# A change to a kernel

A Trainium2 kernel in Tile. Each change is traced through the code before it is run; then its result is given, and at the end why.

## The inputs

From the reference program:

~~~python
D_MODEL = 1024
BATCH = 1
SEQ = 1024
DEPTH = 2
CTX_LEN = 256
GRID_W = 64
D_GROUP = D_MODEL // 4
HG_HEADS = 4
HG_DK = D_GROUP // HG_HEADS
HG_DV = D_GROUP // HG_HEADS
HG_CHUNK = 16
RET_HEADS = 4
RET_DK = D_GROUP // RET_HEADS
RET_DV = D_GROUP // RET_HEADS
RET_CHUNK = 64
ROPE_BASE = 10000.0
GDN_HEADS = 4
GDN_DK = D_GROUP // GDN_HEADS
GDN_DV = D_GROUP // GDN_HEADS
GDN_CHUNK = 64
CONV_K = 3
S5_GROUP = 16
S5_GROUPS = D_GROUP // S5_GROUP
S5_STATE = 64
D_FF = 4 * D_MODEL
N_MOD = 6
EPS = 1e-6
LB_FLOOR = 1e-30
IN_SIZES = (D_GROUP, D_GROUP, D_GROUP, 2 * D_GROUP,
            D_GROUP, D_GROUP, D_GROUP, D_GROUP,
            3 * D_GROUP, D_GROUP, 2 * GDN_HEADS, 2 * GDN_HEADS,
            D_GROUP)
D_IN = sum(IN_SIZES)
kernel_name = 'hybrid_parallel_heads_dit_block'
F32 = jnp.float32
_first_inputs = setup_inputs
_narrow_inputs = setup_inputs
~~~

The reference program's inputs, by name, type and shape:

~~~text
x: float32 [1, 1024, 1024]
c: float32 [1, 1024]
ctx: float32 [1, 256, 1024]
c_ctx: float32 [1024]
mod_w: float32 [2, 1024, 6144]
mod_b: float32 [2, 6144]
norm1_g: float32 [2, 1024]
norm2_g: float32 [2, 1024]
w_in: float32 [2, 1024, 3600]
hgrn_lb_logits: float32 [2, 2, 256]
hgrn_norm_g: float32 [2, 64]
ret_decay_logit: float32 [2, 2, 4]
gdn_conv_w: float32 [2, 3, 3, 768]
gdn_a_log: float32 [2, 2, 4]
gdn_dt_bias: float32 [2, 2, 4]
gdn_norm_g: float32 [2, 64]
s5_lam_re: float32 [2, 2, 16, 64]
s5_lam_im: float32 [2, 2, 16, 64]
s5_log_dt: float32 [2, 2, 16]
s5_b_re: float32 [2, 16, 64, 16]
s5_b_im: float32 [2, 16, 64, 16]
s5_c_re: float32 [2, 16, 16, 64]
s5_c_im: float32 [2, 16, 16, 64]
s5_d: float32 [2, 256]
s5_glu_w: float32 [2, 256, 256]
s5_glu_b: float32 [2, 256]
w_out: float32 [2, 1024, 1024]
mlp_w1: float32 [2, 1024, 4096]
mlp_w2: float32 [2, 4096, 1024]
final_norm_g: float32 [1024]
~~~

## The kernel

This version passes the check below. Parts that the changes do not touch are left out, as marked.

~~~python
import math
import numpy as np
import concourse.bass as bass
import concourse.tile as tile
from concourse import mybir
F32 = mybir.dt.float32
F32R = mybir.dt.float32r
AF = mybir.ActivationFunctionType
ALU = mybir.AluOpType
MULT, ADD, SUB = ALU.mult, ALU.add, ALU.subtract
L, D, T, TC, TL = 2, 1024, 1280, 256, 1024
EPS = 1e-6
def host_consts():
    f = np.float32
# ... lines 15 to 23 stand in the diff
    c['lmask'] = np.stack(lm, 1)
    rel = (np.arange(128)[None] - i[:, None]).astype(f)
    c['relp'] = np.stack([np.maximum(rel, 0), np.maximum(-rel, 0)], 1).astype(f)
    c['relm'] = np.stack([rel >= 0, rel <= 0], 1).astype(f)
    q = np.arange(128, dtype=f)
    c['qidx'] = np.broadcast_to(np.stack([q + 1, 128 - q])[None], (128, 2, 128)).astype(f).copy()
    c['kidx'] = np.stack([127 - q, q], 1).astype(f)
    half = 32
    inv = (10000.0 ** (-np.arange(half, dtype=np.float64) / half)).astype(f)
    ang = (np.arange(T, dtype=f)[:, None] * inv[None]).astype(np.float64)
    cos, sin = np.cos(ang).T, np.sin(ang).T
    c['rtab'] = np.stack([np.concatenate([cos, cos, cos, cos], 0), np.concatenate([-sin, sin, -sin, sin], 0)], 1)
    return {k: np.ascontiguousarray(v.astype(f)) for k, v in c.items()}
class K:
    pass
def bc(ap, shape):
    return ap.to_broadcast(shape)
def load_const(k, name):
    a = k.I[name]
    t = k.cpool.tile(list(a.shape), F32, name='c_' + name)
    k.nc.sync.dma_start(t, a)
    k.c[name] = t
    return t
def mx(k, name):
    tag, bufs = k.mxt
# ... lines 49 to 89 stand in the diff
    live = []
    for g in gens:
        live = [g] + live
        live = [x for x in live if next(x, live) is not live]
        yield
    while live:
        live = [x for x in live if next(x, live) is not live]
        yield
# ... lines 98 to 106 left out
Y2 = (slice(0, 64), slice(64, 128))
XY = ((0, 0), (1, 1), (0, 1), (1, 0))
def hgrn(k, l, need_ctx):
    nc = k.nc
    tp = k.tp
# ... lines 112 to 119 left out
    def products(key, query, other=0):
        z = QZ[zi[0] % 2]
        zi[0] += 1
        n, two, s = query.shape[1:]
        for y in range(2):
            nc.scalar.activation(z[Y2[y], y].rearrange('p (b two s) -> p b two s', two=two, s=s), query[Y2[y]], AF.Copy)
        ps = mx(k, 'hg_pa')
# ... lines 127 to 131 left out
        k.pace('hp', m)
        return ps.rearrange('p (b i) -> p b i', i=64)
    def stage1(sg):
        t0 = sg * 256
        full = need_ctx or sg > 0
        F = tp.tile([128, 2, 2, 256], F32, name='hg_f', tag='hg_f', bufs=1)
        nc.sync.dma_start(F.rearrange('p d k t -> p (d k) t'),
                          k.z[l][2:6, :, t0:t0 + 256].rearrange('k p t -> p k t'))
# ... lines 140 to 149 left out
        if full:
            q = tp.tile([128, 512], F32, name='hg_q', tag='hg_q', bufs=1)
            nc.sync.dma_start(q.rearrange('p (k t) -> p k t', k=2),
                              k.z[l][0:2, :, t0:t0 + 256].rearrange('k p t -> p k t'))
# ... lines 154 to 159 left out
            nc.vector.tensor_tensor(Q, bc(q[:, None, :], [128, 2, 512]), F.rearrange('p d k t -> p d (k t)'), op=MULT)
# ... lines 161 to 164 left out
            nc.vector.tensor_tensor(AD, ps, bc(k.c['dmask'][:, None, :], [128, 8, 64]), op=MULT)
        Tt = F.rearrange('p d k t -> p (d k t)')
        for li, s in enumerate((1, 2, 4, 8, 16, 32, 64)):
            nb = 256 // s
            if full:
                kp = tp.tile([128, 512], F32, name='hg_kp', tag='hg_kp', bufs=2)
                nc.scalar.activation(kp.rearrange('p (b two s) -> p b two s', two=2, s=s), pick(KK, s, 0, 512, 0), AF.Copy)
                ps = products(kp, pick(Q, s, 0, 512, 1), s // 64)
                if s < 64:
                    nc.vector.copy_predicated(AD, bc(k.c['lmask'].bitcast(mybir.dt.uint32)[:, li, None, :], [128, 8, 64]), ps)
                else:
                    for x in range(2):
                        nc.scalar.activation(A[Y2[x], :, 1 - x], ps[Y2[x]], AF.Copy)
# ... lines 178 to 180 left out
            t2 = Tt.rearrange('p (b two) -> p b two', two=2)
            nc.vector.tensor_tensor(Tn, t2[:, :, 0], t2[:, :, 1], op=MULT)
            kv4 = KK.rearrange('p d (b two s) -> p d b two s', two=2, s=s)
            sh = [128, nb, s]
            nc.gpsimd.tensor_tensor(kv4[:, 0, :, 0, :], kv4[:, 0, :, 0, :], bc(tv[:, 0, :, 1:2], sh), op=MULT)
            nc.gpsimd.tensor_tensor(kv4[:, 1, :, 1, :], kv4[:, 1, :, 1, :], bc(tv[:, 1, :, 0:1], sh), op=MULT)
            if full:
                qv4 = Q.rearrange('p d (b two s) -> p d b two s', two=2, s=s)
                nc.vector.tensor_tensor(qv4[:, 0, :, 1, :], qv4[:, 0, :, 1, :], bc(tv[:, 0, :, 0:1], sh), op=MULT)
                nc.vector.tensor_tensor(qv4[:, 1, :, 0, :], qv4[:, 1, :, 0, :], bc(tv[:, 1, :, 1:2], sh), op=MULT)
# ... lines 191 to 194 left out
        for c in range(2):
            ps = mx(k, 'hg_pt')
            for h2 in range(2):
                for d in range(2):
                    m = nc.tensor.transpose(ps[:, (h2 * 2 + d) * 128:(h2 * 2 + d) * 128 + 128],
                                            KK[:, d, h2 * 256 + c * 128:h2 * 256 + c * 128 + 128], k.c['ident'])
            k.pace('ht', m)
            kt = tp.tile([128, 2, 2, 2, 64], F32, name='hg_kt', tag='hg_kt', bufs=2)
            nc.scalar.activation(kt.rearrange('p k d y e -> p (k d y e)'), ps, AF.Copy)
            kts.append(kt)
        yield
        ps = mx(k, 'hg_pk')
# ... lines 207 to 214 left out
        k.pace('hk', m)
        nc.scalar.activation(SB[:, sg * 2:sg * 2 + 2].rearrange('p c k v -> p (c k v)'), ps[:, 256:512], AF.Copy)
# ... lines 217 to 229 left out
        ps = mx(k, 'hg_po')
# ... lines 231 to 242 left out
        k.pace('ho', m)
        OQ = OQs[sg] = tp.tile([128, 2, 2, 256], F32, name='hg_oq', tag='hg_oq', bufs=4)
        nc.scalar.activation(OQ[:, 0].rearrange('p k t -> p (k t)'), ps, AF.Copy)
        nc.vector.tensor_copy(OQ[:, 1].rearrange('p k t -> p (k t)'), Q[:, 1])
    def chain(c):
        p = bwd_next(c, 2, 10)
        if p is None:
            return
        for tl in range(2):
            nc.vector.scalar_tensor_tensor(SB[:, c, tl], SB[:, p, tl], CD[:, 1, tl, c:c + 1], SB[:, c, tl],
                                           op0=MULT, op1=ADD)
    def stage3(sg):
        O, Qb = OQs[sg][:, 0], OQs[sg][:, 1]
        ps = mx(k, 'hg_po').rearrange('p (k t) -> p k t', k=2)
# ... lines 257 to 262 left out
        k.pace('h3', m)
        nc.vector.tensor_tensor(O[:, :, :n * 128], O[:, :, :n * 128], ps[:, :, :n * 128], op=ADD)
        yield
        yield from gnorm(k, l, O, 6, sg, 256 * EPS, k.hgg[:, l:l + 1], 0)
# ... lines 267 to 271 left out
    for sg in range(1, 5):
# ... lines 273 to 275 left out
    yield from piped([stage3(sg) for sg in range(4, 0, -1)])
# ... lines 277 to 285 left out
    S = k.tp.tile([128, 10, 2, 2, 64], F32, name='rt_S', tag='rt_S')
# ... lines 287 to 320 left out
        kt = k.tp.tile([128, 2, 2, 256], F32, name='rt_kt', tag='rt_kt', bufs=1)
# ... lines 322 to 344 left out
        for tl in range(2):
# ... lines 346 to 386 left out
    yield from piped([stage1(sg) for sg in range(NS)])
    for c in range(9, 1, -1):
        chain(c, bwd_next(c, 2, 10), 1)
    yield from piped([stage2(sg) for sg in range(0 if need_ctx else 1, NS)])
def hg_params(k):
    nc = k.nc
    p = k.cpool
# ... lines 394 to 398 left out
    nc.vector.tensor_tensor(e, lg, bc(m[:, None, :], [128, 2, 4]), op=SUB)
# ... lines 400 to 402 left out
    nc.vector.tensor_tensor(e, e, bc(m[:, None, :], [128, 2, 4]), op=MULT)
# ... lines 404 to 416 left out
def ret_params(k):
    nc = k.nc
    p = k.cpool
# ... lines 420 to 431 left out
def ret_tables(k, l):
    nc = k.nc
    c = {}
    for n in ('relp', 'relm', 'qidx', 'kidx'):
        a = k.I[n]
        c[n] = k.tp.tile(list(a.shape), F32, name='c_' + n, tag=dict(relp='rt_xs', relm='rt_x', qidx='rt_x').get(n, 'rp_' + n),
# ... lines 438 to 444 left out
        for tl in range(2):
# ... lines 446 to 464 left out
def host_consts_gdn():
    f = np.float32
    c = {}
    k, p = np.arange(128)[:, None] % 64, np.arange(64)[None]
    c['gtri'] = np.stack([k <= p, k > p, k >= p, k < p, k >= 0 * p], 1).astype(f)
    j, i = np.arange(128)[:, None] % 64, np.arange(64)[None]
    c['gmask'] = np.stack([j <= i, j >= i], 1).astype(f)
    return {k: np.ascontiguousarray(v.astype(f)) for k, v in c.items()}
# ... lines 473 to 483 left out
def gdn_params(k):
    nc = k.nc
    p = k.cpool
# ... lines 487 to 497 left out
    k.gdg = p.tile([128, 2], F32, name='gdg5')
    nc.vector.tensor_scalar(k.gdg, t, 0.5, None, op0=MULT)
# ... lines 500 to 508 left out
def gdn_conv(k, l, need_ctx, kq, vp):
    nc = k.nc
    cv = lambda nm, i: (vp if i == 'v' else kq).tile([128, T], F32, name=nm, tag='gd_cv', bufs=3 if i == 'v' else k.ncv)
    gs = lambda nm, sh: k.gs.tile(sh, F32, name=nm, tag=nm, bufs=1)
    tk = lambda: kq.tile([128, 512], F32, name='gd_tk', tag='gd_tk', bufs=k.ntk)
    g = k.g
    row = {'q': 14, 'k': 16, 'v': 18}
    kv = k.kv[l]
    order = [(n, tl) for tl in range(2) for n in 'kq'] + [('v', 0), ('v', 1)]
    first = lambda nm: TC if nm == 'q' and not need_ctx else 0
    loaded = {}
    def load(i):
        if i < 6:
            nm, tl = order[i]
            t0 = first(nm)
            p, bufs = (vp, 1) if nm == 'v' else (kq, 2)
            x = loaded[nm, tl] = p.tile([128, T], F32, name='gd_xi', tag='gd_xi', bufs=bufs)
            nc.sync.dma_start(x[:, t0:], k.z[l][row[nm] + tl][:, t0:])
    load(0)
    def conv(nm, tl):
        t0 = first(nm)
# ... lines 530 to 533 left out
        nc.scalar.activation(y[:, t0:], x[:, t0:], AF.Copy, scale=w(1, 1))
        xl, yl = [t[:, TC:].rearrange('p (r w) -> p r w', w=64) for t in (x, y)]
        for a in range(3):
            for b in range(3):
# ... lines 538 to 543 left out
                if a == 1 and t0 == 0:
# ... lines 545 to 548 left out
        nc.scalar.activation(th[:, t0:], y[:, t0:], AF.Tanh, scale=0.5)
        nc.vector.scalar_tensor_tensor(y[:, t0:], th[:, t0:], 1.0, y[:, t0:], op0=ADD, op1=MULT)
        if nm != 'v':
            sq = cv('gd_x', nm)
            nc.scalar.activation(sq[:, t0:], y[:, t0:], AF.Square)
            nc.sync.dma_start(kv[t0 // 64:, :, 'kq'.index(nm) + 2, tl].rearrange('n p c -> p n c'),
                              y[:, t0:].rearrange('p (n c) -> p n c', c=64))
            return t0, y, sq
        return t0, y, None
    def tokens(nm, tl, y):
        t = cv('gd_x', nm)
        for c0 in (0, 4, 8):
            n = min(4, 10 - c0) * 128
            pt = mx(k, 'gd_pt')
            for c in range(0, n, 128):
                nc.tensor.transpose(pt[:, c:c + 128], y[:, c0 * 128 + c:c0 * 128 + c + 128], k.c['ident'])
            nc.scalar.activation(t[:, c0 * 128:c0 * 128 + n], pt[:, :n], AF.Copy)
        t = t.rearrange('p (n y c) -> p n y c', n=10, y=2)
# ... lines 567 to 575 stand in the diff
        for c in range(20):
            for r in Y2:
                nc.tensor.matmul(pk[r, c:c + 1], sq[r, c * 64:c * 64 + 64], k.c['gtri'][r, 4, 0:1], start=True, stop=True)
        nc.vector.tensor_scalar(ssk[:, tl], pk[:, 0:20], 4 * EPS, None, op0=ADD)
        nc.gpsimd.tensor_tensor(rk[:, tl], ssk[:, tl], k.mhalf[:, :20], op=ALU.pow)
# ... lines 581 to 592 stand in the diff
            na = 2 if c0 * 64 >= t0 else 1
            for i in range(4):
                c = slice((c0 + i) * 64, (c0 + i) * 64 + 64)
                for a in range(na):
                    for r in Y2:
                        nc.tensor.matmul(v[r, i, a], ky[r, c], (ky, qy)[a][r, c], start=True, stop=True)
            t = tk().rearrange('p (n a c) -> p n a c', n=4, a=2)
            nc.vector.tensor_tensor(t[:, :, 0], v[:, :, 0], bc(k.c['gtri'][:, None, 1], [128, 4, 64]), op=MULT)
            if na == 2:
                nc.scalar.activation(t[:, :, 1], v[:, :, 1], AF.Copy)
            for a in range(na):
                nc.sync.dma_start(k.kk[l][c0:c0 + 4, :, a, tl].rearrange('n p c -> p n c'), t[:, :, a])
        yield
    for tl in range(2):
# ... lines 607 to 609 left out
def gdn_stats(k, l):
    nc = k.nc
    g = k.g
    gs = lambda nm, sh: k.gs.tile(sh, F32, name=nm, tag=nm, bufs=1)
# ... lines 614 to 619 left out
    ST = gs('gd_st', [128, 4, 20, 2, 2])
    la, be, s1, s2 = (ST[:, i] for i in range(4))
    rk, ssk = g['rk'], g['ssk']
    rks = gs('gd_rks', [128, 20, 2, 2])
    ri = tmp('gd_ri', [128, 20, 2])
    def by_step(dst, src, d):
        if d == 0:
            nc.vector.tensor_copy(dst(slice(0, 20)), src(slice(0, 20)))
        else:
            for s in (slice(0, 4), slice(4, 20)):
                nc.vector.tensor_copy(dst(s), rev(src(s), 1))
    for d in range(2):
        by_step(lambda s: la[:, s, :, d], lambda s: AB[:, s, 0, :, d], d)
        by_step(lambda s: be[:, s, :, d], lambda s: AB[:, s, 1, :, d], d)
        by_step(lambda s: rks[:, s, :, d], lambda s: rk[:, :, s].rearrange('p h c -> p c h'), d)
    fl = lambda a: a.rearrange('p c h d -> p c (h d)')
    f2 = lambda a: a.rearrange('p c h d -> p (c h d)')
    nc.vector.tensor_tensor(fl(la), fl(la), bc(k.gdt[:, l, None, :], [128, 20, 4]), op=ADD)
# ... lines 638 to 642 left out
    nc.vector.tensor_tensor(fl(la), fl(la), bc(k.gna[:, l, None, :], [128, 20, 4]), op=MULT)
    nc.scalar.activation(f2(be), f2(be), AF.Tanh, scale=0.5)
    nc.vector.tensor_scalar(f2(be), f2(be), 0.5, 0.5, op0=MULT, op1=ADD)
    B2 = gs('gd_B2', [128, 20, 2, 2])
# ... lines 647 to 653 left out
    nc.vector.tensor_tensor(ri, rk.rearrange('p h c -> p c h'), ssk.rearrange('p h c -> p c h'), op=MULT)
    by_step(lambda s: s1[:, s, :, 1], lambda s: ri[:, s], 1)
    pg = mx(k, 'gd_g')
    pgv = pg[:, 0:320].rearrange('p (a c h d) -> p a c h d', a=4, c=20, h=2)
    for d in range(2):
        for a, m in enumerate(((0, 1, 4), (2, 3, 4))[d]):
            for r in Y2:
                nc.tensor.matmul(pgv[r, a, :, :, d], k.c['gtri'][r, m], la[r, :, :, d], start=True, stop=True)
    GE = gs('gd_ge3', [128, 3, 20, 2, 2])
    nc.scalar.activation(GE.rearrange('p a c h d -> p (a c h d)'), pg[:, 0:240], AF.Exp)
    Gp = gs('gd_gp', [128, 20, 2, 2])
    nc.vector.tensor_copy(f2(Gp), pg[:, 0:80])
    eg1 = gs('gd_eg1', [128, 20, 2, 2])
# ... lines 667 to 670 left out
    g.update(s1=s1, s2=s2, B2=B2, Gp=Gp, eg1=eg1, ekd=GE[:, 1], ctot=GE[:, 2])
def gdn_main(k, l, need_ctx, fp):
# ... lines 673 to 680 left out
    sc = lambda a, st: bc(a[:, st].rearrange('p h d -> p (h d)')[:, :, None], [128, 4, 64])
    Sst = []
    def front(b0):
        full = need_ctx or b0 >= 4
# ... lines 685 to 690 left out
        tiles = [(M, k.kk[l][:, :, 0])]
# ... lines 692 to 698 left out
        for d in range(2):
            E = early('gd_E', half, 2)
            ef = E.rearrange('p n h c -> p (n h c)')
            pG = mx(k, 'gd_pg')
            gp = bc(by_chunk(Gp, d)[:, :, :, None], half)
            nc.vector.tensor_tensor(E, bc(k.c['dmask'][:, None, None, :], half), gp, op=MULT)
            nc.tensor.matmul(pG, k.c['halves'], ef, start=True, stop=True)
# ... lines 706 to 713 left out
            nc.gpsimd.tensor_tensor(M[:, d], M[:, d], bc(by_chunk(B2, d)[:, :, :, None], half), op=MULT)
            if full:
                nc.vector.tensor_tensor(A[:, d], A[:, d], bc(k.c['gmask'][:, d, None, None], half), op=MULT)
# ... lines 717 to 719 left out
        blk = lambda y, b: (slice(64 * y + 32 * b, 64 * y + 32 * b + 32), slice(32 * b, 32 * b + 32), (2 * y + b) * 16)
# ... lines 721 to 729 left out
        for j in range(1, 31):
            sh = [nl, 31 - j, j]
            u = tmp[:nl, :(31 - j) * j].rearrange('p (r c) -> p r c', c=j)
            eng.tensor_tensor(u, bc(TL[:nl, j + 1:, j:j + 1], sh), bc(TL[:nl, j:j + 1, :j], sh), op=MULT)
# ... lines 734 to 751 left out
    def back(w):
        M, TT, XX = w['M'], w['TT'], w['XX']
        Yn = k.tp.tile([128, 2, BS, 2, 32], F32, name='gd_Yn', tag='gd_Yn', bufs=1)
        pY = mx(k, 'gd_py')
        v = pY.rearrange('p (d s h c) -> p d s h c', s=4, h=2, d=2)
        for s in range(BS):
            for h2 in range(2):
                for d in range(2):
                    for y in range(2):
                        lo, hi = slice(64 * y, 64 * y + 32), slice(64 * y + 32, 64 * y + 64)
                        rhs = TT[hi, 0, s, h2, 32:64] if d == 0 else XX[hi, s, h2]
                        nc.tensor.matmul(v[lo, d, s, h2], M[hi, d, s, h2, 0:32], rhs, start=True, stop=True)
        for y in range(2):
            lo = slice(64 * y, 64 * y + 32)
            nc.scalar.activation(Yn[lo].rearrange('p d s h c -> p (d s h c)'), pY[lo], AF.Copy)
        pZ = mx(k, 'gd_pz')
        v = pZ.rearrange('p (d s h c) -> p d s h c', s=4, h=2, d=2)
        for s in range(BS):
            for h2 in range(2):
                for d in range(2):
                    for y in range(2):
                        lo, hi = slice(64 * y, 64 * y + 32), slice(64 * y + 32, 64 * y + 64)
# ... lines 774 to 778 left out
        for y in range(2):
            lo, hi = slice(64 * y, 64 * y + 32), slice(64 * y + 32, 64 * y + 64)
            nc.scalar.activation(TT[lo, 0, :, :, 32:64], v[lo, 0], AF.Copy)
            nc.scalar.activation(TT[hi, 1, :, :, 0:32], v[hi, 1], AF.Copy)
    def step(st, i, w):
        full = need_ctx or st >= 4
        TT = w['TT']
        at = (i, BS - 1 - i)
# ... lines 787 to 791 left out
        s3 = lambda a: bc(a[:, st][:, :, :, None], [128, 2, 2, 64])
        S = Sst[-1] if st else None
# ... lines 794 to 798 left out
        if st:
# ... lines 800 to 804 left out
            k.pace('g1', m)
# ... lines 806 to 812 left out
        p2 = mc(k, 'gd_p2')
        u = p2[:, 0:256].rearrange('p (h d c) -> p h d c', h=2, d=2)
# ... lines 815 to 818 left out
        k.pace('g2', m)
# ... lines 820 to 823 left out
        if st < 19:
            v3 = p2[:, 256:512].rearrange('p (h d c) -> p h d c', h=2, d=2)
# ... lines 826 to 829 left out
            k.pace('g3', m)
# ... lines 831 to 838 left out
        if full:
# ... lines 840 to 849 left out
            k.pace('go', m)
            OE = tile_('gd_OE', [128, 2, 2, 64], 2)
            nc.scalar.activation(OE.rearrange('p h d c -> p (h d c)'), po[:, 0:256], AF.Copy)
            for d in range(2):
                c0 = chunk_of(st, d) * 64
                nc.sync.dma_start(k.og[l][d, :, :, c0:c0 + 64].rearrange('h p c -> p h c'), OE[:, :, d])
# ... lines 856 to 864 left out
            with k.tc.high_priority(offset=k.chainprio):
                step(b * BS + i, i, fr[b])
            yield
def gdn_out(k, l, need_ctx):
    nc = k.nc
    def out(sg):
        o = [k.tp.tile([128, 2, 256], F32, name='gd_o', tag='rt_x', bufs=3) for d in range(2)]
# ... lines 872 to 878 stand in the diff
    g = lambda n: np.asarray(inp[n])
    dup = lambda a: np.concatenate([a, a], 0)
    gp = lambda a: dup(a.transpose(3, 0, 1, 2))
    dt = np.broadcast_to(g('s5_log_dt')[..., None], (2, 2, 16, 64))
    o['s5base'] = np.stack([gp(g('s5_lam_re')), gp(g('s5_lam_im')), gp(dt)], 1)
    b = [dup(g(n).transpose(2, 0, 1, 3)) for n in ('s5_b_re', 's5_b_im')]
    c = [dup(g(n).transpose(3, 0, 1, 2)) for n in ('s5_c_re', 's5_c_im')]
# ... lines 886 to 889 left out
def s5_params(k):
    nc = k.nc
    p = k.cpool
# ... lines 893 to 900 left out
        return k.tp.tile([128, 64], F32, name=f'sb{n_[0]}', tag=f'sb{n_[0]}', bufs=1)
# ... lines 902 to 929 left out
    C3 = float(2 * np.pi - C1 - C2)
# ... lines 931 to 937 left out
        sg = 1.0 if i % 4 == 1 else -1.0
# ... lines 939 to 967 left out
    for n in (1, 2, 4):
        sh = [128, 64, n]
        ar, ai = bc(PR[:, :, n:n + 1], sh), bc(PI[:, :, n:n + 1], sh)
# ... lines 971 to 978 left out
    for i, (t, b, sg) in enumerate(((PR, PI, 1.0), (PI, PR, -1.0))):
# ... lines 980 to 1014 left out
    k.s5.update(d=dg[:, 0], hb=hb)
# ... lines 1016 to 1021 left out
def s5_tables(k, l):
# ... lines 1023 to 1026 left out
    for qi in range(4):
        q4 = slice(4 * qi, 4 * qi + 4)
# ... lines 1029 to 1045 left out
        for d in range(2):
            f_r, f_i = bc(fr[:, d, :, None], sh), bc(fi[:, d, :, None], sh)
# ... lines 1048 to 1067 left out
                nc.tensor.transpose(ps[:, g * 128:g * 128 + 128], ee[:, g].rearrange('p s c -> p (s c)'), k.c['ident'])
# ... lines 1069 to 1123 left out
def s5(k, l, need_ctx):
    nc = k.nc
    tp = k.tp
# ... lines 1127 to 1138 left out
        for (t0, nn, n0) in ((0, 32, 0), (TC, 128, 32)):
# ... lines 1140 to 1144 left out
                    m = nc.tensor.transpose(ps[:nn, si * 128:si * 128 + 128], src, k.c['ident'])
# ... lines 1146 to 1156 left out
    def quarter(qi):
        tl, hq = qi // 2, qi % 2
# ... lines 1159 to 1169 left out
        for d in range(2):
# ... lines 1171 to 1186 left out
            t1, t2 = (tile_('s5_t1', [128, 2, NB], 's5_t1', 3) for _ in range(2))
# ... lines 1188 to 1190 left out
            V.tensor_tensor(t2, pp[0], sn, op=MULT)
            V.tensor_tensor(xr, xr, t1, op=ADD)
            G.tensor_tensor(xi, xi, t2, op=SUB)
            for ri in range(2):
                for g in range(2):
                    x = XX[ri][:, g]
                    V.tensor_tensor_scan(x, bc(r8[:, d, g:g + 1], [128, NB]), x, 0.0, op0=MULT, op1=ADD)
            cs, sn = PC[:, d, :, :N1], PS[:, d, :, :N1]
            xr, xi = (XX[ri][:, :, :N1] for ri in range(2))
            t1, t2 = (tile_('s5_t3', [128, 2, NB], 's5_t1', 3)[:, :, :N1] for _ in range(2))
            G.tensor_tensor(t1, xi, sn, op=MULT)
            G.tensor_tensor(t2, xr, sn, op=MULT)
# ... lines 1203 to 1206 left out
            cuts = ((slice(0, N1), slice(1, NB)),) if d == 0 else ((slice(0, 31), slice(0, 31)), (slice(31, N1), slice(32, NB)))
            for y in range(2):
                for a, b in cuts:
                    o = [H[r, y::2, b] if d == 0 else rev(H[r, y::2, b], 2) for r in Y2]
                    V.tensor_tensor(o[0], xr[Y2[y], :, a], t1[Y2[y], :, a], op=SUB)
                    V.scalar_tensor_tensor(o[1], xi[Y2[y], :, a], -1.0, t2[Y2[y], :, a], op0=MULT, op1=SUB)
        if hq == 0:
            YYs[tl] = tile_('s5_yy', [128, 8, NB])
        for g2 in range(2):
            ps = mx(k, 's5_py')
# ... lines 1217 to 1223 left out
            k.pace('sy', m)
            g0 = 4 * hq + 2 * g2
            nc.scalar.activation(YYs[tl][:, g0:g0 + 2, lo:],
                                 ps[:, 0:2 * NB].rearrange('p (g n) -> p g n', g=2)[:, :, lo:], AF.Copy)
# ... lines 1228 to 1230 left out
    def finish(tl):
        YY = YYs[tl]
        for (t0, nn, n0) in segs:
            W = W_()
            for g4 in range(2):
                ps = mx(k, 's5_pw')
                for g in range(4):
                    m = nc.tensor.transpose(ps[:nn, g * 128:g * 128 + 128], YY[:, g4 * 4 + g, n0:n0 + nn], k.c['ident'])
                k.pace('sw', m)
                nc.scalar.activation(rev(W[:nn, :, g4 * 4:g4 * 4 + 4, :], 1).rearrange('p t g c -> p g t c'),
                                     ps[:nn].rearrange('p (g t c) -> p g t c', g=4, t=8), AF.Copy)
            for t4 in range(2):
                ps = mx(k, 's5_pu')
                for t in range(4):
                    m = nc.tensor.transpose(ps[:, t * nn:t * nn + nn], W[:nn, t4 * 4 + t].rearrange('p g c -> p (g c)'),
                                            k.c['ident'][:nn, :nn])
                k.pace('su', m)
                vw = lambda a: a[:, tl, t0:t0 + 8 * nn].rearrange('p (n t) -> p t n', t=8)[:, t4 * 4:t4 * 4 + 4]
                V.scalar_tensor_tensor(vw(XG), vw(UT), s['d'][:, l, tl:tl + 1],
                                       ps[:, 0:4 * nn].rearrange('p (t n) -> p t n', t=4), op0=MULT, op1=ADD)
    blocks = ([(0, 256)] if need_ctx else []) + [(256, 512), (768, 512)]
    def gelu(tl):
        for (b0, bn) in blocks:
            x = XG[:, tl, b0:b0 + bn]
            a = tile_('s5_th', [128, 512], bufs=3)[:, :bn]
            nc.scalar.activation(a, x, AF.Square)
# ... lines 1257 to 1260 left out
    yield from piped([quarter(qi) for qi in range(4)])
    GW = tile_('s5_gw', [128, 2, 256], 's5_h', 2)
    nc.sync.dma_start(GW, k.I['s5glu'][:, l])
    for m in range(2):
        for (b0, bn) in blocks:
            ps = mx(k, 's5_pg')
# ... lines 1267 to 1269 left out
            k.pace('sg', mm)
# ... lines 1271 to 1288 left out
    tl = lambda a: a.reshape(2, 8, 128, -1).transpose(0, 2, 1, 3)
# ... lines 1290 to 1300 left out
def split_st(k, st, shape):
    nc = k.nc
    hi = k.wp.tile(shape, F32R, name='w_hi', tag='w_hi', bufs=k.wb[1])
    lo = k.wp.tile(shape, F32R, name='w_lo', tag='w_lo', bufs=k.wb[1])
    fl = lambda a: a.rearrange({2: 'p a -> p a', 3: 'p a b -> p (a b)', 4: 'p a b c -> p (a b c)'}[len(shape)])
    nc.scalar.activation(fl(hi), fl(st), AF.Copy)
# ... lines 1307 to 1310 left out
def split_w(k, src, shape):
    st = k.wp.tile(shape, F32, name='w_st', tag='w_st', bufs=k.wb[0])
    k.nc.sync.dma_start(st, src)
    return split_st(k, st, shape)
# ... lines 1315 to 1327 left out
def modulation(k, l, r, mp, wtag, tag='mo'):
# ... lines 1329 to 1332 left out
    for kt in range(8):
        for j in range(4):
# ... lines 1335 to 1337 left out
            nc.tensor.matmul(ps[32 * j:32 * j + 2], k.csil[:, kt], w[:, (j % q) * 512:(j % q) * 512 + 512],
                             start=(kt == 0), stop=(kt == 7), tile_position=(0, 32 * j))
# ... lines 1340 to 1345 left out
    for q in range(4):
        nc.tensor.transpose(pt[:, q * 128:q * 128 + 128], MR[:, q * 128:q * 128 + 128], k.c['ident'])
# ... lines 1348 to 1357 left out
def square(k, acc, x, kt, b0, bn):
    nc = k.nc
    a = acc[:, b0:b0 + bn]
    if kt == 0:
        nc.scalar.activation(a, x, AF.Square)
        return
    sq = k.np_.tile([128, 512], F32, name='nr_sq', tag='t2', bufs=k.nt2)[:, :bn]
    nc.scalar.activation(sq, x, AF.Square)
    eng = nc.gpsimd if kt in k.sqp else nc.vector
# ... lines 1367 to 1383 stand in the diff
    s = 1 if b0 == 0 else 0
    sl = slice(b0, b0 + bn)
    rb = rnorm(k, acc, b0, bn)
    for kt in range(8):
        hi, lo = H[kt]
        u = k.np_.tile([128, 512], F32, name='nm_u', tag='t2', bufs=k.nt2)[:, :bn]
        nc.vector.tensor_tensor(u, X(kt)[:, sl], rb[:, :bn], op=MULT)
        a = k.mod[l][:, s, (part + 1) * 8 + kt:(part + 1) * 8 + kt + 1]
        b = k.mod[l][:, s, part * 8 + kt:part * 8 + kt + 1]
        if kt in k.nva:
# ... lines 1394 to 1396 left out
        nc.scalar.activation(hi[:, sl], u, AF.Copy)
        eng = nc.gpsimd if kt in k.nlp else nc.vector
        eng.tensor_tensor(lo[:, sl], u, hi[:, sl].bitcast(F32), op=SUB)
def evict(k, out, ps):
# ... lines 1401 to 1403 left out
    else:
        k.nc.scalar.activation(out, ps, AF.Copy)
def proj_steps(k, l, H, rows, need_ctx):
    nc = k.nc
    def weights(row):
        if row in ('h', 'r'):
# ... lines 1410 to 1415 left out
        for kt in range(8):
# ... lines 1417 to 1428 left out
    def outs(row):
# ... lines 1430 to 1433 left out
        return [(b0, bn, bn, k.z[l][row, :, b0:b0 + bn]) for b0, bn in (ALL if need_ctx or row in CTX_ROWS else LAT)]
    if rows[0] == k.rowsA[0] and 'h' not in rows[:2]:
        W = [weights(r) for r in rows[:2]]
        for b in ALL:
            for r, w in zip(rows[:2], W):
                for o in outs(r):
                    if b[0] <= o[0] < b[0] + b[1]:
                        yield from product(r, w, *o)
        k.rows_done.update(rows[:2])
        rows = rows[2:]
    for r in rows:
        w = weights(r)
        for o in outs(r):
            yield from product(r, w, *o)
        k.rows_done.add(r)
def pace(k, i, m):
    with k.tc.issue_after(m.ins), k.tc.high_priority(offset=-k.lowprio):
        for _ in range(k.npace.get(i, 0)):
            next(k.filler, None)
# ... lines 1453 to 1464 left out
        k.tp, k.mxt = tp, (tag, k.nps[tag])
# ... lines 1466 to 1480 left out
def load_a(k, l, kts, pool, nt, blocks, pair):
# ... lines 1482 to 1484 left out
    for kt, (b0, bn) in [(kt, b) for b in blocks for kt in kts] if few else [(kt, b) for kt in kts for b in blocks]:
        sc = 0.25 if kt >= 6 else 1.0
        if True:
            at = pool.tile([128, 512], F32, name='at', tag='t2', bufs=nt)
            sl = slice(b0, b0 + bn)
            nc.sync.dma_start(at[:, :bn], k.a[l][kt, :, sl])
            nc.scalar.activation(A[kt][0][:, sl], at[:, :bn], AF.Copy, scale=sc)
# ... lines 1492 to 1494 left out
def w_out(k, l, A, blocks, start, done, few=False):
# ... lines 1496 to 1498 left out
    def weights(m):
        for c in [[i for i in kts if i // 4 == j] for j in sorted({i // 4 for i in kts})]:
            hi, lo = split_w(k, k.I['w_o'][l, m, :, c[0]:c[-1] + 1], [128, len(c), 128])
            W.update({(m, kt): (hi[:, j], lo[:, j]) for j, kt in enumerate(c)})
    def product(m, b0, bn):
# ... lines 1504 to 1506 left out
        sl = slice(b0, b0 + bn)
        yield from mm3(k, ps[:, :bn], [W[m, kt] + (A[kt][0][:, sl], A[kt][1][:, sl]) for kt in kts])
# ... lines 1509 to 1511 left out
    if few:
        a, n = kts[0], len(kts)
        for m in range(0, 8, 2):
# ... lines 1515 to 1518 left out
            W.update({(m + i, a + j): (hi[:, i, j], lo[:, i, j]) for i in range(2) for j in range(n)})
        for b0, bn in blocks:
            for m in range(8):
                yield from product(m, b0, bn)
        return
    for m in range(8):
        weights(m)
        for b0, bn in blocks:
            yield from product(m, b0, bn)
def mlp(k, l, H, X, blocks, final):
# ... lines 1529 to 1532 left out
    def up(W, hid, b0, bn):
        hi, lo = hid
        sl = slice(b0, b0 + bn)
# ... lines 1536 to 1538 left out
        r = k.xp.tile([128, 512], F32, name='up_r', tag='t2', bufs=k.nt2)
        q = k.xp.tile([128, 512], F32, name='up_q', tag='t2', bufs=k.nt2)
        nc.scalar.activation(r[:, :bn], ps[:, :bn], AF.Relu)
        nc.gpsimd.tensor_tensor(q[:, :bn], r[:, :bn], r[:, :bn], op=MULT)
        nc.scalar.activation(hi[:, sl], q[:, :bn], AF.Copy)
# ... lines 1544 to 1546 left out
    def down(hs, ws, m, b0, bn):
        s = 1 if b0 == 0 else 0
        sl = slice(b0, b0 + bn)
        ps = mmt(k, 'dn_ps')
        c = slice((m % 4) * 128, (m % 4) * 128 + 128)
# ... lines 1552 to 1556 left out
    for f in range(0, 32, 2):
# ... lines 1558 to 1569 left out
        if prev is not None:
# ... lines 1571 to 1583 left out
def program(k):
    from contextlib import ExitStack
    nc, tc = k.nc, k.tc
    with ExitStack() as es:
        pool = lambda st, name, **kw: st.enter_context(tc.tile_pool(name=name, bufs=1, **kw))
        near = lambda st, name, **kw: pool(st, name, reuse_waits='tile', **kw)
        k.cpool = pool(es, 'c')
        k.dp = pool(es, 'dp', space=bass.MemoryType.DRAM)
        k.psum = pool(es, 'ps', space=bass.MemoryType.PSUM)
        k.sp, k.gs = pool(es, 'sp'), pool(es, 'gs')
# ... lines 1594 to 1599 stand in the diff
        k.kk, k.og, k.kv = dt('kk', [20, 128, 2, 2, 64]), dt('og', [2, 2, 128, T]), dt('kv', [20, 128, 4, 2, 64])
        xs = dt('xs', [8, 128, T])[0]
        k.lanes = [k.dp.tile([3, 64, 32, 32], F32, name=f'lanes{i}') for i in range(10)]
        k.toep = [k.dp.tile([2, 16, 2, 240], F32, name=f'toep{i}') for i in range(8)]
        k.pace = lambda i, m: pace(k, i, m)
        k.rows_done = set()
        k.filler = iter(())
        k.li = k.ti = k.wc = k.ec = k.mi = 0
        k.mml = DENSE
        k.vecs = k.cpool.tile([128, 136], F32, name='vecs')
        nc.sync.dma_start(k.vecs, k.I['vecs'])
# ... lines 1611 to 1619 stand in the diff
        nc.vector.scalar_tensor_tensor(k.csil, k.csil, 1.0, cc, op0=ADD, op1=MULT)
        nc.vector.tensor_scalar(k.csil.rearrange('p a b -> p (a b)'), k.csil.rearrange('p a b -> p (a b)'), 0.5, None, op0=MULT)
        k.mod = {l: k.cpool.tile([128, 2, 48], F32, name=f'mod{l}') for l in range(2)}
        hs = ExitStack()
        k.wp = near(es, 'wp', side='right')
        with ExitStack() as st:
            k.np_ = pool(st, 'n0')
            xt = [k.np_.tile([128, T], F32, name=f'x0{i}') for i in range(8)]
            acc = k.np_.tile([128, T], F32, name='nr_acc')
            for kt in range(8):
                nc.sync.dma_start(xt[kt], k.I['xT'][kt])
            run(modulation(k, 0, 0, k.np_, ('w_mo', 6, 2)))
            for kt in range(8):
                for b in ALL:
                    square(k, acc, xt[kt][:, b[0]:b[0] + b[1]], kt, *b)
            with ExitStack() as st2:
                k.tp = near(st2, 'su', side='right')
                gdn_params(k)
                s5_params(k)
            k.hp = near(hs, 'hp', side='right')
# ... lines 1640 to 1646 stand in the diff
            need = l == 0
            blocks = ALL if need else LAT
            xsrc = k.I['xT'] if l == 0 else xs
            k.mml = ('mm',)
            k.g = {}
            k.rows_done.clear()
            k.wpool, k.ecm = k.balance[0]
            k.filler = proj_steps(k, l, H, k.rowsA, need)
# ... lines 1655 to 1658 left out
            with ExitStack() as st:
                gv, gc, su, tb = (near(st, f'{n}{l}') for n in ('gv', 'gc', 'su', 'tb'))
                with hi():
                    for i, _ in enumerate(within(k, gdn_conv(k, l, need, gc, gv), su, 'mx')):
# ... lines 1663 to 1668 left out
            with ExitStack() as st, hi():
                gs, fp = near(st, f'gs{l}'), near(st, f'gf{l}')
                run(within(k, gdn_main(k, l, need, fp), gs, 'mx'))
            finish_rows(k, [0, 1, 2, 3, 4, 5, 6, 7, 'h'])
            with ExitStack() as st, hi():
                run(within(k, hgrn(k, l, need), near(st, f'hg{l}'), 'mx'))
# ... lines 1675 to 1677 left out
            with ExitStack() as st:
                s5p, wa = near(st, f's5{l}'), near(st, 'wa')
                rtp = near(st, f'rt{l}', side='right')
                def first():
                    pair = lambda: [wa.tile([128, T], F32R, name=n, tag='h', bufs=4) for n in ('ahi', 'alo')]
                    def start(m, b0, bn):
                        x = wa.tile([128, 512], F32, name='xp', tag='t2', bufs=k.nwa)[:, :bn]
                        nc.sync.dma_start(x, xsrc[m, :, b0:b0 + bn])
                        return x
                    yield from w_out(k, l, load_a(k, l, (0, 1), wa, k.nwa, blocks, pair), blocks, start,
                                     lambda m, b0, bn, x: nc.sync.dma_start(xs[m, :, b0:b0 + bn], x))
                k.filler = first()
                with hi():
                    out = within(k, gdn_out(k, l, need), rtp, 'mx')
                    a, b = within(k, s5(k, l, need), s5p, 'mc'), within(k, ret(k, l, need), rtp, 'mx')
# ... lines 1693 to 1709 left out
            with ExitStack() as st:
                k.xp = k.np_ = near(st, f'ml{l}')
                t0 = blocks[0][0]
                pair = lambda: [k.xp.tile([128, T], F32R, name=n, tag='hid', bufs=k.nhid) for n in ('ahi', 'alo')]
                A = load_a(k, l, (6, 7), k.xp, k.nt2, blocks, pair)
                new_acc = lambda: k.xp.tile([128, T], F32, name='nr_acc', tag='hid', bufs=k.nhid)
                acc = [new_acc()]
                H = [hpair(k) for _ in range(8)]
                def done(m, b0, bn, x):
                    square(k, acc[0], x, m, b0, bn)
                    if m == 7:
                        norm_mod(k, X, acc[0], l, 3, b0, bn, H)
# ... lines 1722 to 1726 left out
                def final(m, b0, bn):
                    k.mml = DENSE
                    if (m, b0) == (0, t0):
                        acc[0] = new_acc()
                    sl = slice(b0, b0 + bn)
                    if m is not None:
                        square(k, acc[0], Xt[m][:, sl], m, b0, bn)
                        return
                    if l == 0:
                        norm_mod(k, X, acc[0], 1, 0, b0, bn, H2)
                        return
                    rb = rnorm(k, acc[0], b0, bn)
                    for kt in range(8):
                        u = k.np_.tile([128, 512], F32, name='nm_u', tag='t2', bufs=k.nt2)
                        nc.vector.scalar_tensor_tensor(u, Xt[kt][:, sl], k.vecs[:, 128 + kt:129 + kt], rb,
# ... lines 1742 to 1750 left out
DENSE = ('mm', 'mx', 'mc', 'mo', 'mm', 'mx', 'mc', 'mx')
DENSE2 = ('mm', 'mx', 'mc', 'mm', 'mx', 'mc', 'mx')
def tune(k):
    k.nps = dict(mm=2, mx=3, mc=2, mo=1)
# ... lines 1755 to 1766 left out
    k.npace = dict(g1=5, g2=4, g3=2, go=2, hp=8, ht=4, hk=4, ho=4, h3=4, gn=4, rt=4, rk=4, ra=4, ro=4, sw=4, su=4, sx=6, sy=6, sg=4)
# ... lines 1768 to 1770 left out
    k.nt2 = 5
# ... lines 1772 to 1777 left out
def host_inputs(inputs):
    o = {}
    for f in (host_consts, host_consts_gdn):
        o.update(f())
    for f in (host_params, host_params_gdn, host_params_s5, host_dense):
        o.update(f(inputs))
    return o
def kernel(**inputs):
    import concourse.bacc as _bacc
    from concourse.bass_utils import run_bass_kernel_spmd as _run
    nc = _bacc.Bacc("TRN2", target_bir_lowering=False, num_devices=1)
    arrays, k = {}, K()
    k.I, k.c = {}, {}
    for name, a in host_inputs(inputs).items():
        arrays['in_' + name] = a
        k.I[name] = nc.dram_tensor('in_' + name, a.shape, F32, kind="ExternalInput").ap()
# ... lines 1794 to 1800 left out
    return np.ascontiguousarray(out.reshape(D, TL).T)[None]
~~~

## The check

Each version is built for the chip and then run in the instruction-level simulator with its race detector on. The run must end, and the outputs must be finite and agree with the reference within bounds. A version can fail by a data race, a semaphore race, a deadlock, NaN or inf, wrong values, a read of memory that it has not written, or a refusal by the build. The simulator fills memory that was never written with NaN and refuses most reads of bytes that still belong to an earlier tile. Tile gives a tile its slot at its first write; tiles of one tag take their slots in the order in which the code first writes them, while other ready work may be reordered; a deadlock over slots is found when the kernel is built. The race detector takes semaphore waits and drains, with what follows from them, as order. Queue order serves between TensorE's matmuls and transposes, except in the row-tile case below; on another engine it does not order a compute instruction's write after an earlier compute instruction's read, whatever the distance. It also counts as data races, when nothing orders them, two engines on one PSUM bank and 32-partition quadrant, reads included; two matmuls from different row tiles of one tiling mode into one bank and quadrant; and two Pool instructions in which different Q7 cores both read or both write the same 16 partitions, the cores being counted from each operand's start partition. A wait on an engine's compute instruction covers its earlier compute instructions. Most reads of SBUF or PSUM bytes last written under another tensor's name are refused, padding included.

## Change 1, to the kernel above

~~~diff
--- before.py
+++ after.py
@@ -15,9 +15,9 @@
     c = {}
     i = np.arange(128)
     c['ident'] = np.eye(128, dtype=f)
-    c['sel8'] = (np.arange(8)[:, None, None] == np.arange(4)[None, :, None] * 2 + (i // 64)[None, None, :]).astype(f)
+    c['sel'] = (i[:, None, None] == 32 * np.arange(4)[None, :, None] + (i // 64)[None, None]).astype(f)
+    c['heads'] = (i[:, None] // 64 == np.arange(32)[None] % 2).astype(f)
     c['halves'] = (i[:, None] // 64 == i[None] // 64).astype(f)
-    c['hmask'] = (i[:, None] // 64 == np.arange(2)[None]).astype(f)
     p, j = i[:, None] % 64, np.arange(64)[None]
     c['dmask'] = (p == j).astype(f)
     lm = [((p // (2 * s) == j // (2 * s)) & (p // s != j // s)).astype(f) for s in (1, 2, 4, 8, 16, 32)]
@@ -49,41 +49,43 @@
     return k.psum.tile([128, 512], F32, name=name, tag=tag, bufs=bufs)
 def mc(k, name):
     return k.psum.tile([128, 512], F32, name=name, tag='mc', bufs=k.nmc)
-def gnorm(k, l, o, gtile, seg, eps, gv, kt, eq=None):
+def sums(k, p, weight, x):
+    for i in range(x.shape[1] // 128):
+        m = k.nc.tensor.matmul(p[32 * i:32 * i + 32, :128], weight, x[:, i * 128:i * 128 + 128], start=True, stop=True,
+                               tile_position=(0, 32 * i))
+    return m
+def spread(k, p, r, n):
+    q = slice(0, 32 * n)
+    for i in range(n):
+        m = k.nc.tensor.matmul(p[:, i * 128:i * 128 + 128], k.c['sel'][q, i], r[q], start=True, stop=True)
+    return m
+def gnorm(k, l, o, gtile, seg, eps, gv, kt):
     nc = k.nc
     t0 = seg * 256
     tp = k.tp
     gate = tp.tile([128, 2, 256], F32, name='gn_gate', tag='gn_gate', bufs=2)
     nc.sync.dma_start(gate, k.z[l][gtile:gtile + 2, :, t0:t0 + 256].rearrange('k p t -> p k t'))
-    sq = tp.tile([128, 2, 256], F32, name='gn_sq', tag='gn_sq', bufs=1)
-    nc.scalar.activation(sq, o, AF.Square)
+    if eps is None:
+        eq = tp.tile([128, 128], F32, name='gn_eq', tag='gn_eq', bufs=2)
+        nc.sync.dma_start(eq, k.eq[l][seg])
+    sq = tp.tile([128, 512], F32, name='gn_sq', tag='gn_sq', bufs=1)
+    nc.scalar.activation(sq.rearrange('p (k t) -> p k t', k=2), o, AF.Square)
     p2 = mx(k, 'gn_ss')
-    for pr in range(2):
-        for tl in range(2):
-            m = nc.tensor.matmul(p2[:, pr * 4 + tl * 2:pr * 4 + tl * 2 + 2], sq[:, tl, pr * 128:pr * 128 + 128],
-                                 k.c['hmask'], start=True, stop=True)
-    k.pace('gn', m)
-    ms = tp.tile([128, 8], F32, name='gn_ms', tag='gn_ms', bufs=2)
-    if eq is None:
-        nc.vector.tensor_scalar(ms, p2[:, :8], 1.0 / 64, float(eps), op0=MULT, op1=ADD)
+    k.pace('gn', sums(k, p2, k.c['heads'], sq))
+    ms = tp.tile([128, 128], F32, name='gn_ms', tag='gn_ms', bufs=1)
+    if eps is None:
+        nc.vector.scalar_tensor_tensor(ms, p2[:, :128], 1.0 / 64, eq, op0=MULT, op1=ADD)
     else:
-        nc.vector.scalar_tensor_tensor(ms, p2[:, :8], 1.0 / 64, eq[:, seg * 2:seg * 2 + 2].rearrange('p c h -> p (c h)'),
-                                       op0=MULT, op1=ADD)
-    r = tp.tile([128, 8], F32, name='gn_r', tag='gn_r', bufs=2)
-    nc.gpsimd.tensor_tensor(r, ms, k.mhalf[:, :8], op=ALU.pow)
+        nc.vector.tensor_scalar(ms, p2[:, :128], 1.0 / 64, float(eps), op0=MULT, op1=ADD)
+    r = tp.tile([128, 128], F32, name='gn_r', tag='gn_r', bufs=1)
+    nc.gpsimd.tensor_tensor(r, ms, bc(k.mhalf[:, :1], [128, 128]), op=ALU.pow)
     th = tp.tile([128, 2, 256], F32, name='gn_th', tag='gn_sq', bufs=1)
     nc.scalar.activation(th, gate, AF.Tanh, scale=0.5)
     nc.vector.scalar_tensor_tensor(gate, th, 1.0, gate, op0=ADD, op1=MULT)
     yield
-    nc.tensor.transpose(p2[:8, 128:256], r, k.c['ident'])
-    rt = tp.tile([8, 128], F32, name='gn_rt', tag='gn_rt', bufs=2)
-    nc.scalar.activation(rt, p2[:8, 128:256], AF.Copy)
-    p3 = mx(k, 'gn_rb').rearrange('p (k t) -> p k t', k=2)
-    for pr in range(2):
-        for tl in range(2):
-            m = nc.tensor.matmul(p3[:, tl, pr * 128:pr * 128 + 128], k.c['sel8'][:, pr * 2 + tl], rt, start=True, stop=True)
-    k.pace('gn', m)
-    nc.vector.tensor_tensor(o, o, p3, op=MULT)
+    p3 = mx(k, 'gn_rb')
+    k.pace('gn', spread(k, p3, r, 4))
+    nc.vector.tensor_tensor(o, o, p3.rearrange('p (k t) -> p k t', k=2), op=MULT)
     nc.vector.scalar_tensor_tensor(o, o, 0.5 if gv is None else gv, gate, op0=MULT, op1=MULT)
     nc.sync.dma_start(k.a[l][kt:kt + 2, :, t0:t0 + 256].rearrange('k p t -> p k t'), o)
 def piped(gens):
@@ -567,9 +569,8 @@
         for x, p in enumerate(Y2):
             for y, r in enumerate(Y2):
                 nc.sync.dma_start(kv[x::2, r, 'kv'.index(nm), tl].rearrange('n p c -> p n c'), t[p, :, y])
-    ssk, eq = gs('gd_ssk', [128, 2, 20]), gs('gd_eq', [128, 10, 4])
-    rk = gs('gd_rk', [128, 2, 20])
-    g.update(ssk=ssk, eq=eq, rk=rk)
+    ssk, rk = gs('gd_ssk', [128, 2, 20]), gs('gd_rk', [128, 2, 20])
+    g.update(ssk=ssk, rk=rk)
     for tl in range(2):
         _, ky, sq = conv('k', tl)
         pk = mx(k, 'gd_ss')
@@ -581,12 +582,18 @@
         tokens('k', tl, ky)
         yield
         t0, qy, sq = conv('q', tl)
-        c0 = t0 // 128
-        pk = mx(k, 'gd_ss')
-        for c in range(c0, 10):
-            nc.tensor.matmul(pk[:, c * 2:c * 2 + 2], sq[:, c * 128:c * 128 + 128], k.c['hmask'], start=True, stop=True)
-        nc.vector.tensor_scalar(eq[:, c0:, 2 * tl:2 * tl + 2], pk[:, c0 * 2:20].rearrange('p (c h) -> p c h', h=2),
-                                4 * EPS, 64 * EPS, op0=ADD, op1=MULT)
+        for s0, n in ((0, 4), (4, 1)) if need_ctx else ((1, 4),):
+            pk = mx(k, 'gd_ss')
+            q2 = slice(64 * tl, 64 * tl + 64)
+            for hf in range(2):
+                q = slice(64 * tl + 32 * hf, 64 * tl + 32 * hf + 32)
+                nc.tensor.matmul(pk[q, :n * 128], k.c['heads'],
+                                 sq[:, s0 * 256:(s0 + n) * 256].rearrange('p (n h t) -> p n h t', n=n, h=2)[:, :, hf],
+                                 start=True, stop=True, tile_position=(0, q.start))
+            eq = tk()
+            nc.vector.tensor_scalar(eq[q2, :n * 128], pk[q2, :n * 128], 4 * EPS, 64 * EPS, op0=ADD, op1=MULT)
+            nc.sync.dma_start(k.eq[l][s0:s0 + n, q2].rearrange('n p t -> p n t'),
+                              eq[q2, :n * 128].rearrange('p (n t) -> p n t', n=n))
         for c0 in range(0, 20, 4):
             ps = mx(k, 'gd_kk')
             v = ps.rearrange('p (n a c) -> p n a c', n=4, a=2)
@@ -872,7 +879,7 @@
         for d in range(2):
             nc.sync.dma_start(o[d], k.og[l][d, :, :, sg * 256:sg * 256 + 256].rearrange('h p t -> p h t'))
         nc.vector.tensor_tensor(o[0], o[0], o[1], op=ADD)
-        yield from gnorm(k, l, o[0], 20, sg, None, k.gdg[:, l:l + 1], 4, eq=k.g['eq'])
+        yield from gnorm(k, l, o[0], 20, sg, None, k.gdg[:, l:l + 1], 4)
     yield from piped([out(sg) for sg in range(0 if need_ctx else 1, 5)])
 def host_params_s5(inp):
     o = {}
@@ -1367,17 +1374,15 @@
     eng.tensor_tensor(a, a, sq, op=ADD)
 def rnorm(k, acc, b0, bn):
     nc = k.nc
+    n = bn // 128
     p = mmt(k, 'nr_ps')
-    n = bn // 128
-    for i in range(n):
-        nc.tensor.matmul(p[:, i:i + 1], acc[:, b0 + i * 128:b0 + i * 128 + 128], k.c['ones'], start=True, stop=True)
-    ms = k.np_.tile([128, 4], F32, name='nr_ms', tag='nr_ms', bufs=2)
-    nc.vector.tensor_scalar(ms[:, :n], p[:, :n], 1.0 / D, EPS, op0=MULT, op1=ADD)
-    r = k.np_.tile([128, 4], F32, name='nr_r', tag='nr_r', bufs=2)
-    nc.gpsimd.tensor_tensor(r[:, :n], ms[:, :n], k.mhalf[:, :n], op=ALU.pow)
+    sums(k, p, k.c['ones'], acc[:, b0:b0 + bn])
+    q = slice(0, 32 * n)
+    ms = k.np_.tile([128, 512], F32, name='nr_ms', tag='t2', bufs=k.nt2)[:, :128]
+    nc.vector.tensor_scalar(ms[q], p[q, :128], 1.0 / D, EPS, op0=MULT, op1=ADD)
+    nc.gpsimd.tensor_tensor(ms[q], ms[q], bc(k.mhalf[q, :1], [32 * n, 128]), op=ALU.pow)
     rb = mmt(k, 'nr_rb')
-    for i in range(n):
-        nc.tensor.transpose(rb[:, i * 128:i * 128 + 128], bc(r[:, i:i + 1], [128, 128]), k.c['ident'])
+    spread(k, rb, ms, n)
     return rb
 def norm_mod(k, X, acc, l, part, b0, bn, H):
     nc = k.nc
@@ -1594,6 +1599,7 @@
         dt = lambda n, sh: {l: k.dp.tile(sh, F32, name=f'{n}{l}') for l in range(2)}
         k.z, k.zh, k.zr = dt('z', [24, 128, T]), dt('zh', [10, 128, 272]), dt('zr', [10, 128, 256])
         k.a = dt('a', [8, 128, T])
+        k.eq = dt('eq', [5, 128, 128])
         k.kr = dt('kr', [5, 128, 512])
         k.s5t = dt('s5t', [4, 128, TBO[-1]])
         k.s5x = k.dp.tile([128, 2, 64, 9], F32, name='s5x')
@@ -1611,9 +1617,10 @@
         cc = k.cpool.tile([128, 8, 2], F32, name='cc')
         nc.sync.dma_start(cc, k.I['cc'])
         load_const(k, 'ident')
+        load_const(k, 'sel')
         k.mhalf = k.cpool.tile([128, 20], F32, name='mhalf')
         nc.vector.memset(k.mhalf, -0.5)
-        k.c['ones'] = k.cpool.tile([128, 1], F32, name='ones1')
+        k.c['ones'] = k.cpool.tile([128, 32], F32, name='ones')
         nc.vector.memset(k.c['ones'], 1.0)
         k.csil = k.cpool.tile([128, 8, 2], F32, name='csil')
         nc.scalar.activation(k.csil, cc, AF.Tanh, scale=0.5)
@@ -1640,7 +1647,7 @@
             H = [hpair(k) for _ in range(8)]
             for b in ALL:
                 norm_mod(k, lambda kt: xt[kt], acc, 0, 0, *b, H)
-        for n in ('hmask', 'halves', 'gtri', 'gmask', 'sel8', 'dmask', 'lmask'):
+        for n in ('halves', 'gtri', 'gmask', 'heads', 'dmask', 'lmask'):
             load_const(k, n)
         hi = lambda: tc.high_priority(offset=k.hiprio)
         for l in range(2):
~~~

### Trace

**1. The hunks.**
- Constants: `sel8` and `hmask` go. `sel` [128,4,128] and `heads` [128,32] arrive.
- New `sums` and `spread`. `gnorm` is rewritten, with tags `gn_eq`, `gn_ms`, `gn_r` at [128,128], PSUM `gn_ss`/`gn_rb` from `mx`, and no transpose.
- `gdn_conv`: the SBUF tile `gd_eq` is dropped.
- The q sums go to PSUM `gd_ss`, a `gd_tk` tile and DRAM `k.eq`.
- `gdn_out` drops the `eq=` argument.
- `rnorm` uses `sums`/`spread`, and `nr_ms` joins tag `t2`.
- `k.eq` is [5,128,128] per layer.
- `sel` loads early and `ones` becomes [128,32].
- The late load list gains `heads`.

**2. Constants.** `sel[k,j,m]` is 1 where k = 32j + m//64. `heads[k,c]` is 1 where k//64 = c%2. `sel` is loaded before the first `norm_mod`. `heads` is loaded before `for l in range(2)`, ahead of `gdn_conv` and `gnorm`. `nc.vector.memset(k.c['ones'], 1.0)` covers all 32 columns.

**3. `sums` in `gnorm`.** `sq` is [128,512] with column k·256+t, so block i = 2·tl+pr.
- i=0 writes `p[0:32,:128]`, i=1 writes `p[32:64,:128]`, and i=3 writes `p[96:128,:128]`.
- Each has K=128, M=32, N=128, and the column position 32i equals the output's start partition.
- Do they collide in one bank? All four use row position 0 and different quadrants, so no two row tiles meet.
- Each `start=True` clears bits in its own quadrant only, and nothing accumulates.
- Row 32i+c holds the sum of squares of head c%2. All 128 partitions × 128 columns are written before `p2[:, :128]` is read.

**4. `spread` with n=4.** `out[m,t] = r[32i + m//64, t]` lands at columns 128i. For i=0 these are rows 0 and 1, and for i=3 rows 96 and 97, which hold heads 0 and 1 of that block. `p3.rearrange('p (k t) -> p k t', k=2)` places block i at k = i//2 and half i%2, the same order as `sq`. The zero entries of `sel` multiply finite values, since every row of `r` is a positive number to the power −0.5.

**5. The q sums.** `sq[:, s0*256:(s0+n)*256]` viewed as `p n h t` has t=128, and `[:, :, hf]` streams n·128 columns.
- With `need_ctx`, (0,4) reads columns 0–1023 and (4,1) reads 1024–1279.
- Without it, (1,4) reads 256–1279, which is the range written from `t0 = TC`.
- N=512 fp32 fills exactly one bank.
- For tl=0, q is 0:32 then 32:64. For tl=1 it is 64:96 then 96:128.
- `64*tl + 32*hf` = 32·(2tl+hf), the row group of step 3.
- `eq[q2, :n*128]` reads only the 64 partitions that the two matmuls wrote, and input and output start on the same partition.
- The scalars `4 * EPS, 64 * EPS` are unchanged.

**6. `k.eq` coverage.** tl=0 writes rows 0:64 and tl=1 rows 64:128 of segments s0..s0+n−1. Layer 0 gets segments 0–4. Layer 1 gets segments 1–4, and `gdn_out` runs `range(0 if need_ctx else 1, 5)`, so segment 0 of layer 1 is never read. `k.eq` is a tile of the DRAM pool `k.dp`, so Tile tracks the store before the load, as a read after write on a tile. The SBUF side `'p (n t) -> p n t'` keeps partitions in dim 0 and has contiguous 512-byte runs. `if eps is None` selects the load, and `gdn_out` passes `None` while `hgrn` passes `256 * EPS`. The `gnorm` call in `ret` is left out.

**7. Slots in `gnorm`.** Can `gn_r` at `bufs=1` block across the `yield`? `piped` sets `live = [g] + live`, so the front of segment B is written before the back of segment A.
- B's `pow` writes the single `gn_r` slot and needs A's `spread` to be done.
- A's `spread` needs a slot for `gn_rb` in the PSUM tag. With `mx=3` the first-write order in `gdn_out` is ss_A, ss_B, rb_A, ss_C, rb_B.
- ss_A is freed by `ms_A`. ss_B is freed by `ms_B`, which needs the `gn_ms` slot, freed by `pow_A`. `pow_A` precedes all of this, so rb_A obtains a slot without `pow_B`.
- In `hgrn` the order adds `hg_po`: stage3(B) writes po_B, then gnorm front A. Next tick comes po_C, front B, back A. Every `hg_po` is freed by its own add into `O`, so rb_A waits only on po_C, ss_B or ss_A.
- ss_B needs `sq_B` in tag `gn_sq`, after `th_A`, which the front of A releases through its `gate` product.
- `gn_gate` has 2 slots, with A and B live. C's gate waits for A's back, and ss_C stands after rb_A in the tag order only when written later. In `gdn_out`, tick 3 runs front C then back B, and back A was written in tick 2.
- Queue order: `pow_B` stands before `spread_A` in the code but on Pool, while `spread_A` is on TensorE. Slots are given at first write and ready work is reordered, so no cycle forms. The cost is serialisation.
- `p2` is now released before the `yield`, which lowers pressure on `mx`.

**8. `rnorm`.** For bn=512, n=4 and the case is that of steps 3–4, with all rows equal to the full column sum. For bn=256, n=2: `sums` writes partitions 0:64, `ms[q]` reads 0:64, and `spread` runs K=64 from partition 0 with `sel[0:64, i]` picking rows 32i and 32i+1. Both K=64 matmuls use row tile 0. They write columns 0:256, and `norm_mod` reads `rb[:, :bn]`. The final norm uses LAT blocks, where `u` and `rb` are full width. A later K=128 matmul reusing the bank waits on the Vector readers of `rb`, which themselves waited on the matmuls.

**9. Tag `t2`.** `nr_ms` holds one of five slots from `tensor_scalar` to the end of `spread`. `spread` needs a `mmt` slot, and `p` is freed by the `tensor_scalar`. The later `nm_u` tiles wait on `rb`, but they come after `nr_ms` in tag order. In `done`, the `x` tile may hold a further slot; the lines that set `x` are left out.

**10. Pool accesses.** Each `pow` has inputs and output starting at partition 0, so core k touches partitions 16k..16k+15 in every operand. The broadcast `k.mhalf[q, :1]` repeats along the free axis only. `pow` in place on `ms[q]` is one instruction with identical ranges, and all its operands are in SBUF. The Vector `scalar_tensor_tensor` takes one PSUM input, `p2`.

**11. Space.** Per partition `sel` adds 2048 B, `sel8` frees 2048 B later, and `heads` and `ones` add about 250 B. `gn_ms` and `gn_r` take 512 B each, `gn_eq` takes 1024 B, and `gn_rt` frees 1024 B. The early load of `sel` changes nothing for a pool that lives throughout. The total cannot be formed from the printed lines.

**12. Weighing.** No step leads to a failure. The riskiest new item is the single `gn_r` slot held across the `yield`. It is closed by `ms` releasing `p2` before the `yield`, so `gn_rb` gets a slot without the next `pow`. The `k.eq` read is closed by `range(0 if need_ctx else 1, 5)`. A slot deadlock or a lack of space remains the residual risk. The forecast is a pass.

Verdict before the run: it passes the check (chance of passing: 66 in 100).

### Result

The version passed the check.

## Why change 1 passed

A near version failed with a data race:

~~~text
PsumBankConflict: PSUM bank conflict (core 0): PE WRITE(nr_rb_564) and the earlier PE WRITE(nr_rb_564) both use PSUM bank 4, partitions 0-31, and nothing orders them: the earlier instruction is PE instruction #31 and engine PE is only synchronized with PE instructions through #18. PSUM collision: two Tensor Engine matmuls from different row tiles (stationary operands at SBUF partitions 0 and 32, tiling mode 32x128) write the same PSUM bank quadrant (partitions 0-127 and 0-127) without ordering. The PE array runs different row tiles of one tiling mode concurrently; on trn2 this is NRT error 1004 (PSUM_COLLISION) at 4 or more fp32 columns per matmul and silently wrong sums at 1-2 columns.
[cut]
~~~

From that version to this one:

~~~diff
--- before.py
+++ after.py
@@ -16,5 +16,5 @@
     i = np.arange(128)
     c['ident'] = np.eye(128, dtype=f)
-    c['sel'] = (i[:, None] % 32 == i[None] // 64).astype(f)
+    c['sel'] = (i[:, None, None] == 32 * np.arange(4)[None, :, None] + (i // 64)[None, None]).astype(f)
     c['heads'] = (i[:, None] // 64 == np.arange(32)[None] % 2).astype(f)
     c['halves'] = (i[:, None] // 64 == i[None] // 64).astype(f)
@@ -56,7 +56,7 @@
     return m
 def spread(k, p, r, n):
+    q = slice(0, 32 * n)
     for i in range(n):
-        q = slice(32 * i, 32 * i + 32)
-        m = k.nc.tensor.matmul(p[:, i * 128:i * 128 + 128], k.c['sel'][q], r[q], start=True, stop=True)
+        m = k.nc.tensor.matmul(p[:, i * 128:i * 128 + 128], k.c['sel'][q, i], r[q], start=True, stop=True)
     return m
 def gnorm(k, l, o, gtile, seg, eps, gv, kt):
@@ -1379,5 +1379,5 @@
     sums(k, p, k.c['ones'], acc[:, b0:b0 + bn])
     q = slice(0, 32 * n)
-    ms = k.np_.tile([128, 128], F32, name='nr_ms', tag='nr_ms', bufs=1)
+    ms = k.np_.tile([128, 512], F32, name='nr_ms', tag='t2', bufs=k.nt2)[:, :128]
     nc.vector.tensor_scalar(ms[q], p[q, :128], 1.0 / D, EPS, op0=MULT, op1=ADD)
     nc.gpsimd.tensor_tensor(ms[q], ms[q], bc(k.mhalf[q, :1], [32 * n, 128]), op=ALU.pow)
~~~

The most fragile place is `spread`, whose matmuls all write one PSUM bank, `p[:, i * 128:i * 128 + 128]`, on all 128 partitions. It holds because of `q = slice(0, 32 * n)`: every matmul reads `k.c['sel'][q, i]` and `r[q]` from partition 0, so all of them use the same row tile and TensorE queue order serves. The choice of rows 32i and 32i+1 is made by the zeros and ones of `sel`, now [128,4,128], and not by slicing partitions.

The near version sliced `q = slice(32 * i, 32 * i + 32)`, which made each matmul a K=32 tile at a different start partition. The message names exactly that: two writes of `nr_rb_564` into bank 4, stationary operands at partitions 0 and 32, tiling mode 32x128, so i=0 and i=1 of the `spread` in `rnorm`. The other line that differs, `nr_ms` moving to tag `t2`, changes only an SBUF slot and does not alter the row tile of any matmul.

The rule comes from the message and agrees with the Trainium skill, "PSUM — Partial Sum Buffer": different row tiles of one tiling mode must not write one bank and quadrant unordered, while column tiles on disjoint partitions may. The page reports error 1004 from 4 fp32 columns, and these matmuls write 128. `sums` is the allowed case: K=128, with the output slice `p[32 * i:32 * i + 32]` giving each output its own quadrant. The pass is a simulator result; the chip was not run.

The trace in hindsight. The forecast was right. Step 8 decided it for n=2 (both K=64 matmuls start at partition 0), and step 3 for `sums`. Step 4 checked the values of `spread` at n=4 but not its row tile, and step 12 ranked `gn_r` as the riskiest item rather than the shared bank in `spread`.

Step 7 says "stage3(B) writes po_B, then gnorm front A. Next tick comes po_C, front B, back A" and counts po_C among the slots rb_A may wait on. Both hold.

The pass settles the slot deadlock and space doubts. Steps 6, 9 and 11 rested on left-out lines: the `ret` call, the lines that set `x` for `done`, and the space total.

To carry over. When several matmuls write different columns of one PSUM bank on the same partitions, check the start partition of their stationary and moving operands: slices at 0, 32, 64 or 96 are different row tiles and, in one tiling mode, collide without ordering, while a common start partition keeps them in one tile.
